# A change to a kernel

A Trainium2 kernel in raw Bass. Each change is traced through the code before it is run; then its result is given, and at the end why.

## The inputs

From the reference program:

~~~python
D_MODEL = 2048
BATCH = 1
SEQ = 256
DEPTH = 1
MIX_WIDTH = D_MODEL
DIFF_WIDTH = MIX_WIDTH // 2
MLA_WIDTH = MIX_WIDTH - DIFF_WIDTH
DH_DIFF = 64
DV_DIFF = 2 * DH_DIFF
H_DIFF = DIFF_WIDTH // DV_DIFF
QK_NOPE = 128
QK_ROPE = 64
QK_HEAD = QK_NOPE + QK_ROPE
V_MLA = 128
H_MLA = MLA_WIDTH // V_MLA
Q_LORA = 512
KV_LORA = 256
ROPE_THETA = 10000.0
D_FF = ((8 * D_MODEL + 3 * 256 - 1) // (3 * 256)) * 256
REL_BUCKETS = 32
REL_MAX_DIST = 128
Q_BLOCK = 128
EPS = 1e-6
Q_DIFF_COLS = H_DIFF * 2 * DH_DIFF
K_DIFF_COLS = H_DIFF * 2 * DH_DIFF
V_DIFF_COLS = H_DIFF * DV_DIFF
IN_COLS = Q_DIFF_COLS + K_DIFF_COLS + V_DIFF_COLS + Q_LORA + KV_LORA + QK_ROPE
MIX_WIDTH_2 = D_MODEL
GROUP_WIDTH = MIX_WIDTH_2 // 4
HEAD_DIM = 128
N_HEADS_PER_MIXER = GROUP_WIDTH // HEAD_DIM
CHUNK = 128
SHORT_CONV = 3
CONFORMER_CONV = 31
POOL_WINDOWS = (2, 4, 8, 16)
POOL_GROUP = GROUP_WIDTH // len(POOL_WINDOWS)
D_FF_2 = ((8 * D_MODEL // 3 + 255) // 256) * 256
PLE_DIM = 256
def setup_inputs(seed=0):
    out = dict(first_inputs(seed))
    for name, value in second_inputs(seed + 1).items():
        if name != "x":
            out[name + "_2"] = value
    return out
def setup_inputs(seed=0):
    import zlib
    import numpy as np
    out = dict(_drawn_inputs(seed))
    spreads = {}
    factors = {'g_norm1': 8.0,
     'g_q_diff': 8.0,
     'g_k_diff': 8.0,
     'lambda_vecs': 8.0,
     'g_subln': 24.021,
     'g_q_a': 8.0,
     'g_kv_a': 8.0,
     'g_q_mla': 8.0,
     'g_k_mla': 8.0,
     'g_norm2': 7.48,
     'sgu_ln_g_2': 49.6,
     'sgu_ln_b_2': 200.0,
     'sgu_b_2': 37.192,
     'cf_conv_b_2': 86.373,
     'cf_ln_g_2': 200.0,
     'cf_ln_b_2': 200.0,
     'norm_ple_g_2': 200.0,
     'norm_mix_g_2': 5.242,
     'pool_w_2': 3.689,
     'pool_scale_2': 8.0,
     'norm_ffn_g_2': 8.0,
     'p_2': 8.0,
     'w_ple_gate_2': 8.0,
     'w_ple_proj_2': 8.0}
    for name, (base, spread) in spreads.items():
        noise = np.random.default_rng([zlib.crc32(name.encode()), seed]).standard_normal(out[name].shape)
        drawn = base * np.exp(spread * noise) if base else spread * noise
        out[name] = __import__('jax').numpy.asarray(drawn.astype(out[name].dtype))
    for name, factor in factors.items():
        out[name] = (out[name] * factor).astype(out[name].dtype)
    return out
~~~

## The kernel

This version passes the check below. Parts that the changes do not touch are left out, as marked.

~~~python
import math
from contextlib import ExitStack
import concourse.bass as bass
import numpy as np
from concourse import mybir
F32 = mybir.dt.float32
F32R = mybir.dt.float32r
I32 = mybir.dt.int32
ALU = mybir.AluOpType
ACT = mybir.ActivationFunctionType
AX = mybir.AxisListType
P = 128
S = 256
TT = S // P
D = 2048
KT = D // P
NW = 512
PK = 2
UP = KT // PK
DFF = 5632
FFN_STEPS = DFF // NW
RAW, SPLIT = 6, 3
HEADS = 8
# ... lines 24 to 30 left out
EIGHTHS = 8
# ... lines 32 to 43 left out
AHEAD = SPLIT
GELU_C = math.sqrt(2.0 / math.pi)
CONF_TAPS, SHORT_TAPS = 31, 3
# ... lines 47 to 61 left out
def pool_matrices():
    s, t = np.arange(S)[:, None], np.arange(S)[None, :]
    out = []
    for w in POOL_WINDOWS:
        inside = ((s <= t) & (s > t - w)).astype(np.float64)
# ... lines 67 to 75 stand in the diff
        n += size
# ... lines 77 to 93 stand in the diff
LAT_TAIL = 832 - NW
def in1_piece(p):
    if p < UP * IN1_WOVEN:
        return p % IN1_WOVEN, p // IN1_WOVEN
    return p // UP, p % UP
def in1_end(r):
    return 1 + max(p for p in range(8 * UP) if in1_piece(p)[0] == r)
def in1_width(p):
# ... lines 102 to 108 stand in the diff
OUT2_PIECES = [(u, j) for first, end in ((0, 4), (4, 6), (6, 8)) for u in (0, 1) for j in range(first, end)] + \
# ... lines 110 to 117 stand in the diff
    return 4 + b % (3 if b < AUX["mix1"] else 4)
def aux_before(b):
    return next((k for k in range(b - 1, -1, -1) if aux_bank(k) == aux_bank(b)), None)
def build(nc, io):
    with ExitStack() as ctx:
        def sem(name):
            return ctx.enter_context(nc.semaphore(name))
        base = 16512
        def at(name, kb, shape, dt=F32):
            return nc.alloc_sbuf_tensor_at(name, shape, dt, offset=base + int(kb * 1024))
# ... lines 128 to 132 left out
        fm_hi = at("fm_hi", 68, [P, KT, S], F32R)
        fm_lo = at("fm_lo", 84, [P, KT, S], F32R)
        fm_t = at("fm_t", 84, [P, KT, S])
        gate = at("gate", 100, [P, D])
# ... lines 137 to 142 left out
        col_a, col_b, col_c = columns[:, 0:P], columns[:, P:P + 75], columns[:, 2 * P:2 * P + 4 * CONF_TAPS]
# ... lines 144 to 149 left out
        gain2 = at("gain2", 110.8125, [P, KT])
        shift2 = at("shift2", 110.875, [P, KT])
        unit_gain = at("unit_gain", 110.9375, [P, KT])
# ... lines 153 to 167 left out
        gate2 = at("gate2", 114, [P, D])
# ... lines 169 to 191 left out
        gate2_bias = at("gate2_bias", 122, [P, D])
# ... lines 193 to 199 left out
        mix_hi = at("mix_hi", 114, [P, KT, S], F32R)
        mix_lo = at("mix_lo", 162, [P, KT, S], F32R)
        z = at("z", 130, [P, TT, 4096])
        part = at("part", 16, [P, 2, 4, S])
# ... lines 204 to 211 left out
        sgu_rows = at("sgu_rows", 104, [P, 4, P])
        bn = at("bn", 106, [P, 8, 6])
        mean_var = at("mean_var", 106.25, [P, 8, 2])
# ... lines 215 to 224 stand in the diff
        ps = ctx.enter_context(nc.psum_tensor("ps", [P, 8, NW], F32))
        raw_landed = [sem(f"raw_landed{i}") for i in range(RAW)]
        hi_ready, lo_ready, pieces_used = sem("hi_ready"), sem("lo_ready"), sem("pieces_used")
        ada_landed = [sem(f"ada_landed{i}") for i in range(ADA)]
        ada_used, rows_ready, c_ready, ada_folded = sem("ada_used"), sem("rows_ready"), sem("c_ready"), sem("ada_folded")
        gated, h1_ready, lo_dve = sem("gated"), sem("h1_ready"), sem("lo_dve")
        unit_read, down_read = sem("unit_read"), sem("down_read")
        aux_filled, aux_drained = sem("aux_filled"), sem("aux_drained")
        stage_hi, stage_lo = sem("stage_hi"), sem("stage_lo")
        small_landed, x_landed, consts_ready = sem("small_landed"), sem("x_landed"), sem("consts_ready")
        gate_landed, bias_row_landed = [sem(f"gate_landed{i}") for i in range(ADA)], sem("bias_row_landed")
# ... lines 236 to 248 left out
        bias_used = sem("bias_used")
        tanh_done, hidden_ready, hidden_turned = sem("tanh_done"), sem("hidden_ready"), sem("hidden_turned")
        hid_hi_ready, hid_lo_ready = sem("hid_hi_ready"), sem("hid_lo_ready")
        out_landed = sem("out_landed")
        y_ready, sub_ready, sub_squared = sem("y_ready"), sem("sub_ready"), sem("sub_squared")
        pool_step, silu_step = sem("pool_step"), sem("silu_step")
        x_ready, x_cols, x_squared = sem("x_ready"), sem("x_cols"), sem("x_squared")
        block2_landed, sgu_masked, p_landed, final_landed = sem("block2_landed"), sem("sgu_masked"), sem("p_landed"), sem("final_landed")
        conf_ready, conf_padded, conf_centred = sem("conf_ready"), sem("conf_padded"), sem("conf_centred")
        sq_ready, conf_y, conf_silu = sem("sq_ready"), sem("conf_y"), sem("conf_silu")
        gelu_in, gelu_tanh, v_ready, su_ready = sem("gelu_in"), sem("gelu_tanh"), sem("v_ready"), sem("su_ready")
        short_ready, pooled_ready = sem("short_ready"), sem("pooled_ready")
# ... lines 261 to 266 stand in the diff
                for n, u in enumerate(order):
                    for j in range(UP):
                        p = FIRST[name] + n * UP + j
                        if name == "in2" and (n, j) == (0, RAW):
                            sp.wait_ge(x_cols, 4)
                            for dst, key in ((sgu_g, "sgu_ln_g_2"), (sgu_b, "sgu_ln_b_2")):
                                sp.dma_start(dst[:, :], bass.AP(io[key].tensor, 0, [[0, P], [1, NW]])).then_inc(block2_landed, 16)
                            sp.dma_start(sgu_rows[:, :, :], io["sgu_w_2"].rearrange("h t s -> t h s")).then_inc(block2_landed, 16)
                            sp.dma_start(pool_w[:, :, :], io["pool_w_2"].rearrange("g c d -> c g d")).then_inc(block2_landed, 16)
                            sp.dma_start(pool_m[:, :, :, :], io["pool_m"].rearrange("(t p) w s -> p t w s", p=P)).then_inc(block2_landed, 16)
                        piece(p, p % RAW, view, j, u)
            units("in2", io["w_in_2"], IN2_ORDER)
            for n, (u, j) in enumerate(OUT2_PIECES):
                p = FIRST["out2"] + n
# ... lines 281 to 293 stand in the diff
                sp.wait_ge(ready, n)
                sp.dma_start(out[:, t, h * 1024:(h + 1) * 1024], result[:, t, h * 1024:(h + 1) * 1024]).then_inc(out_landed, 16)
            sp.wait_ge(out_landed, 2 * TT * 16)
        def sp_ffn(sp, piece, name, g_view, u_view, d_view, between=None):
            f = FIRST[name]
            for m in range(2 * UP):
                if m == RAW and between:
                    between()
                piece(f + m, (f + m) % RAW, (g_view, u_view)[m // UP], m % UP, 0)
            with sp.Fori(0, FFN_STEPS - 1) as i:
                for m in range(24):
                    p = i * 24 + f + 16 + m
                    slot = (f + 16 + m) % RAW
                    if m < 16:
                        piece(p, slot, (g_view, u_view)[m // UP], m % UP, i + 1)
                    else:
                        d = m - 16
                        piece(p, slot, d_view, i * 2 + d % 2, d // 2)
            for d in range(8):
                p = f + 16 + 24 * (FFN_STEPS - 1) + d
                piece(p, p % RAW, d_view, (FFN_STEPS - 1) * 2 + d % 2, d // 2)
# ... lines 315 to 321 left out
        def _(sp):
            def piece(p, slot, view, j, u, width=NW):
                if not isinstance(p, int) or p >= RAW:
                    sp.wait_ge(pieces_used, p - RAW + 1)
                sp.dma_start(raw[:, slot, :, 0:width], weight_tile(view, u, j, width)).then_inc(raw_landed[slot], 16)
# ... lines 327 to 363 left out
            for h in range(HEADS):
                ada(ADA_FIRST[G_GATE] + 2 * h)
                ada(ADA_FIRST[G_GATE] + 2 * h + 1)
                if h + 2 < HEADS:
                    sp.wait_ge(bias_used, h + 1)
                    bias_load(h + 2)
            for k in range(HEADS + GATE2_RING):
                gate2_load(k)
# ... lines 372 to 384 stand in the diff
            f, o = FIRST["in2"], FIRST["out2"]
            following = [f + AHEAD + LATE]
            def his(end):
                splits(following[0], end)
                following[0] = end
            def squares_last(u):
                cols = slice(u * NW, (u + 1) * NW)
# ... lines 392 to 437 left out
            for k in range(2):
                act.wait_ge(aux_filled, AUX["pool_w"] + k + 1)
                for e in range(2):
                    g = 2 * k + e
                    last = act.activation(mix_part(3)[:, g, :], ps[:, aux_bank(AUX["pool_w"] + k), e * S:(e + 1) * S], ACT.Copy,
                                          scale=col_b[:, 48 + g:49 + g])
# ... lines 444 to 455 left out
            for k in range(2):
                act.wait_ge(aux_filled, AUX["su"] + k + 1)
                act.activation(mix_part(0)[:, 2 * k:2 * k + 2, :].rearrange("p k t -> p (k t)"), ps[:, aux_bank(AUX["su"] + k), :], ACT.Copy,
                               scale=0.5).then_inc(part_hi, 1)
# ... lines 460 to 466 left out
            act.activation(mix_part(1), part[:, 0, :, :], ACT.Copy).then_inc(part_hi, 1)
            his(o + 11)
            act.wait_ge(conf_y, 1)
            for b in range(4):
                last = act.activation(part[:, 1, b, :], conv[:, b, :], ACT.Tanh, scale=col_half[:, b:b + 1], bias=col_half[:, 4 + b:5 + b])
            last.then_inc(conf_silu, 1)
            his(o + 13)
            act.wait_ge(part_ready, 2)
# ... lines 475 to 486 stand in the diff
                    act.wait_ge(rstd_ready, 5)
                if u >= 2:
# ... lines 489 to 491 left out
                for t in range(TT):
                    if u == 3 and t == 0:
                        act.wait_ge(first_tile, 2)
                    elif u == 3:
                        act.wait_ge(pieces_used, PIECES)
# ... lines 497 to 503 left out
        def act_ffn(env, name, done, operand_while):
            act, split, splits, split_body = env
# ... lines 506 to 523 left out
            first = f + 2 * UP + AHEAD
# ... lines 525 to 531 left out
            hidden_hi(i + done + 1)
            gate_tanh(i, i * 24 + f + 24)
            split_body(i, first, 24, range(8, 20))
            hidden_hi(i + done + 2, last_hi, 0)
# ... lines 536 to 542 stand in the diff
        def _(act):
            def split(p, slot, hi_slot, rounds, width=NW):
                act.wait_ge(raw_landed[slot], rounds)
                if not isinstance(p, int) or p >= SPLIT:
                    act.wait_ge(pieces_used, p - SPLIT + 1)
                act.activation(w_hi[:, hi_slot, :, 0:width], raw[:, slot, :, 0:width], ACT.Copy).then_inc(hi_ready, 1)
            def splits(a, b, width=NW):
                for p in range(a, min(b, PIECES)):
                    split(p, p % RAW, p % SPLIT, 16 * (p // RAW + 1), width)
            def split_body(i, a, body, which):
                for m in which:
                    p = a + m
# ... lines 555 to 562 stand in the diff
                            last = act.activation(dst[:, kt, :], src, ACT.Copy, scale=scale)
                        else:
                            last = act.activation(dst[:, kt, :], src, ACT.Identity, scale=scale, bias=shift[:, kt:kt + 1])
                    last.then_inc(stage_hi, 1)
            def squares_x(before, u):
                act.wait_ge(x_cols, before + u + 1)
                cols = slice(u * NW, (u + 1) * NW)
# ... lines 570 to 572 left out
            def operand_while(p, unit_pieces, before, bank, gain, late=True, ahead=0):
                if not ahead:
                    splits(p + AHEAD, p + 2 * unit_pieces + AHEAD)
                for u in range(4):
                    squares_x(before, u)
                    following = p + (2 + u) * unit_pieces + AHEAD
                    if ahead and u == 0:
                        splits(following, following + 1)
                    if ahead and u == 3:
                        splits(p + 4 * unit_pieces + AHEAD + LATE, p + 4 * unit_pieces + AHEAD + LATE + ahead)
                    operand_hi(fm_hi, gain, 2 * u + 2, bank, 2 * u)
                    if u < 2:
                        splits(following + (ahead if u == 0 else 0), following + unit_pieces)
                    if u == 2 and late:
                        splits(p + 4 * unit_pieces + AHEAD, p + 4 * unit_pieces + AHEAD + LATE)
            def scale_second(q):
                act.activation(y[:, 0, q * NW:(q + 1) * NW], x[:, 0, q * NW:(q + 1) * NW], ACT.Copy,
                               scale=rstd[:, 0:1]).then_inc(y_scaled, 1)
# ... lines 591 to 719 left out
            for u in range(4):
                if u < 3:
                    splits(82 + 8 * u + AHEAD, 90 + 8 * u + AHEAD)
                cols = slice(u * NW, (u + 1) * NW)
                for t in range(TT):
# ... lines 725 to 738 stand in the diff
            rests(FIRST["in2"] + AHEAD, LO_MIX)
            pool.wait_ge(block2_landed, 5 * 16)
            pool.affine_select(out=sgu_rows[:, :, :], in_=sgu_rows[:, :, :], compare_op=ALU.is_ge, fill=0.0, base=0,
                               pattern=[[0, 4], [-1, P]], channel_multiplier=1).then_inc(sgu_masked, 1)
            pool.wait_ge(part_hi, 5)
# ... lines 744 to 755 stand in the diff
                half, steps = ROPE // 2, [0]
                def stepped(ins):
# ... lines 758 to 791 left out
            def rest(p, slot, hi_slot, width=NW):
                pool.wait_ge(hi_ready, p + 1)
                pool.tensor_tensor(w_lo[:, slot, :, 0:width], raw[:, slot, :, 0:width], w_hi[:, hi_slot, :, 0:width],
                                   ALU.subtract).then_inc(lo_ready, 1)
            def rests(a, b, width=NW):
                for p in range(a, min(b, PIECES)):
                    rest(p, p % RAW, p % SPLIT, width)
# ... lines 799 to 803 left out
            def ada(n):
# ... lines 805 to 808 left out
                pool.dma_start(ada_raw[:, n % ADA, :], io["w_ada"][n]).then_inc(ada_landed[n % ADA], 16)
# ... lines 810 to 813 left out
            pool.memset(unit_gain[:, :], 1.0).then_inc(consts_ready, 1)
            pool.wait_ge(pool_step, 1)
            pool.affine_select(out=ident[:, :], in_=ident[:, :], compare_op=ALU.not_equal, fill=1.0, base=0,
                               pattern=[[-1, P]], channel_multiplier=1).then_inc(consts_ready, 1)
# ... lines 818 to 823 stand in the diff
            dve, link, aux, rsqrt = env["dve"], env["link"], env["aux"], env["rsqrt"]
            mean_to_rstd, x_norm, operand_lo, copy_unit = env["mean_to_rstd"], env["x_norm"], env["operand_lo"], env["copy_unit"]
            f, o, lows = FIRST["in2"], FIRST["out2"], env["lows"]
# ... lines 827 to 971 left out
            conf = part[:, 1, :, :].rearrange("p k t -> p (k t)")
# ... lines 973 to 977 left out
            dve.scalar_tensor_tensor(mix_lo[:, 8:12, :].rearrange("p k t -> p (k t)"), conf, 0.5,
                                     mix_hi[:, 8:12, :].rearrange("p k t -> p (k t)"), ALU.mult, ALU.subtract).then_inc(part_lo, 1)
            for u in range(4):
# ... lines 981 to 990 stand in the diff
                if u:
# ... lines 992 to 1011 stand in the diff
                for t in range(TT):
                    e = emb_t[:, u % 2, t, :]
                    dve.wait_ge(emb_tanh, TT * u + t + 1)
                    link(dve.scalar_tensor_tensor(e, e, 1.0, emb[:, t, cols], ALU.add, ALU.mult))
                    if t == TT - 1:
                        dve.sem_inc(unit_read, 1)
                    dve.tensor_tensor(x[:, t, cols], x[:, t, cols], e, ALU.add).then_inc(x_cols, 1)
# ... lines 1019 to 1036 left out
        def dve_ffn(env, name, done, next_gain):
# ... lines 1038 to 1056 left out
            def add_down(m, d, end, pair=lambda d: 4 + 2 * (d % 2)):
                dve.wait_ge(pieces_used, end)
                cols = slice(d * NW, (d + 1) * NW)
                if not done:
                    for t in range(TT):
                        product = ps[:, pair(d) + t, :]
# ... lines 1063 to 1078 left out
            for d in range(4):
                add_down(i * 4 + 4 * done + d, d, i * 24 + f + 34 + 2 * d)
                if d == 1:
                    hidden_lo(i + done + 2, last_hi, last_lo, 0)
            f += 16 + 24 * (FFN_STEPS - 1)
            for d in range(4):
                m = 4 * (done + FFN_STEPS - 1) + d
# ... lines 1086 to 1093 stand in the diff
        @block.vector
        def _(dve):
            counts = {"step": 0, "aux": 0, "stage": OPERANDS["cq"], "low": LO_MIX}
            def link(ins):
                counts["step"] += 1
                ins.then_inc(step, 1)
                dve.wait_ge(step, counts["step"])
# ... lines 1101 to 1117 left out
            def norm_x():
                dve.wait_ge(sumsq_act, 5)
                link(dve.tensor_reduce(ssq[:, 0:2], x_sq.rearrange("p (t u) -> p t u", t=TT), AX.X, ALU.add))
                mean_to_rstd(2, D)
                dve.sem_inc(rstd_ready, 1)
                for q in range(4):
                    dve.tensor_scalar(y[:, 1, q * NW:(q + 1) * NW], x[:, 1, q * NW:(q + 1) * NW], rstd[:, 1:2], None,
                                      ALU.mult).then_inc(y_ready, 1)
# ... lines 1126 to 1133 left out
            def operand_lo(hi, lo, gain, banks, start=0):
                for k in range(start, banks):
                    bank = aux()
                    counts["stage"] += 1
                    dve.wait_ge(stage_hi, counts["stage"])
                    for kt in (2 * k, 2 * k + 1):
                        last = dve.scalar_tensor_tensor(lo[:, kt, :], bank[:, kt % 2 * S:(kt % 2 + 1) * S], gain[:, kt:kt + 1],
                                                        hi[:, kt, :], ALU.mult, ALU.subtract)
                    last.then_inc(stage_lo, 1)
                    dve.wait_ge(stage_lo, counts["stage"])
                    dve.sem_inc(aux_drained, 1)
            def h2_lo(k):
                bank = aux()
                counts["stage"] += 1
                dve.wait_ge(stage_hi, counts["stage"])
                if k >= 4:
                    dve.wait_ge(stage_lo, counts["stage"] - 4)
                for kt in (2 * k, 2 * k + 1):
                    last = dve.tensor_scalar(stage[:, k % 4, kt % 2 * S:(kt % 2 + 1) * S], bank[:, kt % 2 * S:(kt % 2 + 1) * S],
                                             gain2[:, kt:kt + 1], shift2[:, kt:kt + 1], ALU.mult, ALU.add)
                link(last)
                dve.sem_inc(aux_drained, 1)
                dve.tensor_tensor(fm_lo[:, 2 * k:2 * k + 2, :].rearrange("p k t -> p (k t)"), stage[:, k % 4, :],
                                  fm_hi[:, 2 * k:2 * k + 2, :].rearrange("p k t -> p (k t)"), ALU.subtract).then_inc(stage_lo, 1)
            def rest(p):
                slot, width = p % RAW, in1_width(p) if p < FIRST["q_b"] else NW
                dve.wait_ge(hi_ready, p + 1)
                dve.tensor_tensor(w_lo[:, slot, :, 0:width], raw[:, slot, :, 0:width], w_hi[:, p % SPLIT, :, 0:width],
                                  ALU.subtract).then_inc(lo_dve, 1)
# ... lines 1163 to 1171 left out
            def lows(end):
                for p in range(counts["low"], end):
                    rest(p)
                counts["low"] = max(counts["low"], end)
                if end == LO_POOL:
                    counts["low"] = LO_PLE
# ... lines 1178 to 1389 left out
            for s in range(2 * HEADS + 2):
# ... lines 1391 to 1410 left out
                if s in (13, 14):
                    t = s - 13
                    v = y[:, t, 0:1024].rearrange("p (h d) -> p h d", d=VW)
# ... lines 1414 to 1429 stand in the diff
                        gate2_piece(HEADS + k // 3)
# ... lines 1431 to 1436 stand in the diff
                        if t == 0:
                            dve.wait_ge(first_tile, 1)
                        else:
                            dve.wait_ge(pieces_used, end)
                        dve.tensor_tensor(evac2[:, t, :], ps[:, 2 * ((15 + u) % 2) + t, :], gate[:, cols], ALU.mult).then_inc(last_gated, 1)
                        dve.wait_ge(last_gated, t + 1)
                        dve.tensor_tensor(x[:, t, cols], x[:, t, cols], evac2[:, t, :], ALU.add).then_inc(x_ready, 1)
                    dve.wait_ge(x_ready, 5)
                    dve.sem_inc(unit_read, 1)
                    continue
                dve.wait_ge(pieces_used, end)
                for t in range(TT):
                    last = dve.tensor_tensor(evac2[:, t, :], ps[:, 2 * ((15 + u) % 2) + t, :], gate[:, u * NW:(u + 1) * NW], ALU.mult)
                last.then_inc(unit_read, 1)
                dve.wait_ge(unit_read, 16 + u)
                for t in range(TT):
# ... lines 1453 to 1472 stand in the diff
            pe, fill, turn_tiles, turn_y, product, unit, unit_by_tiles = (env[k] for k in ("pe", "fill", "turn_tiles", "turn_y", "product", "unit", "unit_by_tiles"))
            f = FIRST["in2"]
            def z_unit(n, part=None):
                if n == 0:
# ... lines 1477 to 1485 stand in the diff
                return lambda kt, t: tile[:, t, kt * P:(kt + 1) * P]
            def column_sums(tile):
# ... lines 1488 to 1490 left out
                last.then_inc(aux_filled, 1)
# ... lines 1492 to 1525 left out
            for t in range(TT):
# ... lines 1527 to 1530 left out
                last.then_inc(aux_filled, 1)
# ... lines 1532 to 1534 left out
            turn_tiles(2, token_tiles(work[:, 0, :].rearrange("p (t n) -> p t n", t=TT)))
            pe.wait_ge(su_ready, 1)
            turn_tiles(2, token_tiles(work[:, 1, :].rearrange("p (t n) -> p t n", t=TT)))
# ... lines 1538 to 1544 stand in the diff
            out_part(0, 2, range(4, 8))
            pe.wait_ge(unit_read, N_OUT1 + 8)
            turn_tiles(2, token_tiles(z[:, :, 1536:2048]))
# ... lines 1548 to 1556 left out
            env["turn_x"](4, 0)
            out_part(2, 18, range(4, 16))
# ... lines 1559 to 1591 stand in the diff
                pe.wait_ge(hidden_ready, n)
                for k in range(4):
# ... lines 1594 to 1597 left out
            def down(m, p, like, ds=range(4)):
                for d in ds:
                    pe.wait_ge(down_read, LEAD + m + d - 1)
# ... lines 1601 to 1622 left out
            pe.wait_ge(hid_lo_ready, done + FFN_STEPS)
            for d in range(4):
                if d >= 2:
                    pe.wait_ge(down_read, LEAD + m + d - 1)
                    env["turn_x"](8 if done else 0, d - 2)
# ... lines 1628 to 1635 stand in the diff
            def fill():
                b = counts["aux"]
                counts["aux"] += 1
# ... lines 1639 to 1642 left out
            def turn_tiles(banks, src, start=0):
                for k in range(start, banks):
                    bank = fill()
                    for e in range(2):
                        for t in range(TT):
                            last = pe.transpose(bank[:, e * S + t * P:e * S + (t + 1) * P], src(2 * k + e, t), ident[:, :])
                    last.then_inc(aux_filled, 1)
            def turn_y(n, start=0, banks=8):
                def src(kt, t):
                    if t == 0 and kt % 4 == 0:
                        pe.wait_ge(y_scaled, 4 * (n - 1) + kt // 4 + 1)
                        pe.wait_ge(y_ready, 4 * (n - 1) + kt // 4 + 1)
                    return y[:, t, kt * P:(kt + 1) * P]
                turn_tiles(banks, src, start)
            def product(hi, lo, kts, p, banks, width=NW, like=None, operand_after=None, mixers=False, part=None, tiles=range(TT)):
                like = p if like is None else like
                for kt in part or range(kts):
                    piece = like + kt // PK
# ... lines 1661 to 1663 left out
                    if kt % PK == 0:
                        if operand_after is not None:
                            pe.wait_ge(stage_lo, operand_after + kt // 2 + 1)
                        by_dve, count = low_count(piece)
# ... lines 1668 to 1676 left out
            def unit(r, hi, lo, kts, p, width=NW, operand_after=None, mixers=False, part=None):
                if r >= 2 and (part is None or part.start == 0):
                    pe.wait_ge(unit_read, r - 1)
                product(hi, lo, kts, p, (ps[:, 2 * (r % 2), :], ps[:, 2 * (r % 2) + 1, :]), width, None, operand_after, mixers, part)
            def unit_by_tiles(r, hi, lo, p, late):
                early = KT - PK * late
                unit(r, hi, lo, KT, p, part=range(0, early))
                banks = (ps[:, 2 * (r % 2), :], ps[:, 2 * (r % 2) + 1, :])
                product(hi, lo, KT, p, banks, part=range(early, KT), tiles=(0,)).then_inc(first_tile, 1)
                product(hi, lo, KT, p, banks, part=range(early, KT), tiles=(1,))
            def ada(n):
# ... lines 1688 to 1699 left out
                for q in range(4):
                    kt = 4 * m + q if group < EIGHTHS else m
# ... lines 1702 to 1711 left out
            def turn_columns(group):
                pe.wait_ge(rows_ready, group + 1)
                bank = fill()
                rows = mod_rows[:, group % 4, :] if group < G_SHIFT2 else half_rows[:, group - G_SHIFT2, :]
# ... lines 1716 to 1724 stand in the diff
                for q in range(4):
                    bank = fill()
                    pe.matmul(bank, ones[32 * q:32 * q + 1, :], row[32 * q:32 * q + 1, :], start=True, stop=True)\
                      .then_inc(aux_filled, 1)
            def turn_x(before, u):
# ... lines 1730 to 1733 left out
            def in1(p):
                r, j = in1_piece(p)
                bank, width = IN1_BANKS[r], in1_width(p)
                product(fm_hi, fm_lo, KT, p - j, (ps[:, bank, :], ps[:, bank + 1, :]), width, operand_after=OPERANDS["h1"],
                        part=range(PK * j, PK * j + PK))
# ... lines 1739 to 1879 left out
            for u in range(4):
                if u == 3:
                    unit_by_tiles(15 + u, fm_hi, fm_lo, FIRST["out1"] + UP * u, SPLIT)
                    continue
# ... lines 1884 to 1890 stand in the diff
WEIGHTS = ("w_in", "w_q_b", "w_kv_b", "w_out", "w_gate", "w_up", "w_down", "w_in_2", "w_out_2", "w_gate_2", "w_up_2", "w_down_2",
           "w_ple_proj_2", "w_ple_gate_2")
# ... lines 1893 to 1899 left out
    for first, end, part in ADA_GROUPS:
# ... lines 1901 to 1940 left out
    arrays, io, given = {}, {}, {}
# ... lines 1942 to 1949 left out
        io[name] = nc.dram_tensor(f"in_{name}", a.shape, F32, kind="ExternalInput").ap()
# ... lines 1951 to 1954 left out
~~~

## The check

Each version is built for the chip and then run in the instruction-level simulator with its race detector on. The run must end, and the outputs must be finite and agree with the reference within bounds. A version can fail by a data race, a semaphore race, a deadlock, NaN or inf, wrong values, a read of memory that it has not written, or a refusal by the build. The simulator fills memory that was never written with NaN and refuses most reads of bytes that still belong to an earlier tile.

## Change 1, to the kernel above

~~~diff
--- before.py
+++ after.py
@@ -67,9 +67,9 @@
         out.append(inside / np.minimum(t + 1, w) - (s == t))
     return np.stack(out, axis=1).astype(np.float32)
 def stages():
-    sizes = (("in1", 8 * UP), ("q_b", 3 * 2), ("kv_b", 4), ("out1", 4 * UP),
+    sizes = (("in1", 8 * UP), ("q_b", 3 * 2), ("kv_b", 4), ("out1", 4 * UP), ("ple_p", 4),
              ("ffn1", FFN_STEPS * (2 * UP + 4 * 2)), ("in2", 8 * UP), ("out2", 4 * UP),
-             ("ffn2", FFN_STEPS * (2 * UP + 4 * 2)), ("ple_p", 4), ("ple_g", 4 * UP))
+             ("ffn2", FFN_STEPS * (2 * UP + 4 * 2)), ("ple_g", 4 * UP))
     first, n = {}, 0
     for name, size in sizes:
         first[name] = n
@@ -77,17 +77,16 @@
     return first, n
 FIRST, PIECES = stages()
 LO_DVE = FIRST["ffn1"] + UP
-LO_MIX, LO_POOL, LO_PLE = FIRST["in2"] + 6, FIRST["ffn2"] + UP, FIRST["ple_p"]
+LO_MIX, LO_POOL, LO_PLE = FIRST["in2"] + 6, FIRST["ffn2"] + UP, FIRST["ple_g"] + 6
+LOW_RANGES = ((FIRST["ple_p"], True), (FIRST["ffn1"], False), (LO_DVE, True), (LO_MIX, False), (LO_POOL, True), (LO_PLE, False),
+              (PIECES, True))
 def low_count(p):
-    if p < LO_DVE:
-        return True, p + 1
-    if p < LO_MIX:
-        return False, p + 1 - LO_DVE
-    if p < LO_POOL:
-        return True, LO_DVE + p + 1 - LO_MIX
-    if p < LO_PLE:
-        return False, LO_MIX - LO_DVE + p + 1 - LO_POOL
-    return True, LO_DVE + LO_POOL - LO_MIX + p + 1 - LO_PLE
+    start, counts = 0, {True: 0, False: 0}
+    for end, by_dve in LOW_RANGES:
+        if p < end:
+            return by_dve, counts[by_dve] + p + 1 - start
+        counts[by_dve] += end - start
+        start = end
 IN1_ORDER = (6, 7, 0, 1, 2, 3, 4, 5)
 IN1_WOVEN = 3
 IN1_BANKS = (0, 2, 4, 2, 0, 2, 0, 2)
@@ -102,7 +101,8 @@
     return LAT_TAIL if in1_piece(p)[0] == 1 else NW
 IN2_ORDER = (5, 6, 7, 0, 1, 2, 4, 3)
 N_SMALL = 3
-N_OUT1, N_OUT2 = 19, 31
+N_OUT1, N_OUT2 = 23, 35
+N_PLE = 19
 MIX_ORDER = (3, 0, 1, 2)
 LATE, LATE_TILES = 1, 4
 MIX_TILES = [4 * g + k for g in MIX_ORDER for k in range(4)]
@@ -110,8 +110,8 @@
     [(u, j) for u in (2, 3) for j in range(UP)]
 OUT2_ENDS = (14, 16, 24, 32)
 LEAD = 4
-AUX = {"cols": (2, 9, 10, 11, 12, 13, 14, 15, 19, 20), "cq": 16, "ckv": 18, "mix1": 21, "gate": 29, "h2": 33, "gate2": 41, "in2": 45, "conf": 53, "pool": 56, "pool_w": 58, "su": 64, "ffn2": 70, "p": 78, "ple": 79}
-OPERANDS = {"h1": 0, "cq": 8, "ckv": 10, "mix1": 11, "h2": 19}
+AUX = {"cols": (2, 9, 10, 11, 12, 13, 14, 15, 19, 20), "cq": 16, "ckv": 18, "mix1": 21, "gate": 29, "p": 33, "gate2": (34, 35, 40, 41), "h2": (36, 37, 38, 39, 42, 43, 44, 45), "in2": 46, "conf": 54, "pool": 57, "pool_w": 59, "su": 65, "ffn2": 71, "ple": 79}
+OPERANDS = {"h1": 0, "cq": 8, "ckv": 10, "mix1": 11, "p": 19, "h2": 20, "in2": 28, "ffn2": 36, "ple": 44}
 def aux_bank(b):
     if b in AUX["cols"][:EIGHTHS]:
         return 6
@@ -215,10 +215,12 @@
         pool_m = at("pool_m", 197, [P, TT, 4, S])
         sgu_wt = at("sgu_wt", 186.75, [P, 4, P])
         pool_w = at("pool_w", 205, [P, 4, P])
-        p_rows = at("p_rows", 198, [P, TT, S])
-        p_hi = at("p_hi", 200, [P, 2, S], F32R)
-        p_lo = at("p_lo", 202, [P, 2, S], F32R)
-        emb = at("emb", 130, [P, TT, D])
+        p_rows = at("p_rows", 201, [P, TT, S])
+        p_hi = at("p_hi", 203, [P, 2, S], F32R)
+        p_lo = at("p_lo", 205, [P, 2, S], F32R)
+        emb_first = at("emb_first", 162, [P, TT, D])
+        emb = at("emb", 178, [P, TT, D])
+        emb_kept = nc.dram_tensor("emb_kept", (P, TT, D), F32, kind="Internal").ap()
         emb_t = at("emb_t", 146, [P, 2, TT, NW])
         final_g = at("final_g", 100, [P, D])
         result = at("result", 154, [P, TT, D])
@@ -261,6 +263,7 @@
         part_ready, part_hi, part_lo = sem("part_ready"), sem("part_hi"), sem("part_lo")
         tap_done, emb_tanh = sem("tap_done"), sem("emb_tanh")
         last_act, last_dve, first_tile, last_gated = sem("last_act"), sem("last_dve"), sem("first_tile"), sem("last_gated")
+        emb_spilled, emb_landed = sem("emb_spilled"), sem("emb_landed")
         block = ctx.enter_context(nc.Block())
         def sp_block2(sp, piece):
             def units(name, view, order):
@@ -281,13 +284,10 @@
                 piece(p, p % RAW, io["w_out_2"], MIX_TILES[j * PK] // PK, u)
             def before_ffn2():
                 sp.wait_ge(x_cols, 8)
-                sp.dma_start(p_rows[:, :, :], io["p_2"].rearrange("b (t p) c -> p (b t) c", p=P)
-                             if len(io["p_2"].shape) == 3 else io["p_2"].rearrange("(t p) c -> p t c", p=P)).then_inc(p_landed, 16)
+                sp.wait_ge(emb_spilled, 16)
+                sp.dma_start(emb[:, :, :], emb_kept).then_inc(emb_landed, 16)
                 sp.dma_start(final_g[:, :], bass.AP(io["final_norm_g_2"].tensor, 0, [[0, P], [1, D]])).then_inc(final_landed, 16)
             sp_ffn(sp, piece, "ffn2", io["w_gate_2"], io["w_up_2"], io["w_down_2"], before_ffn2)
-            for u in range(4):
-                p = FIRST["ple_p"] + u
-                piece(p, p % RAW, io["w_ple_proj_2"], 0, u)
             units("ple_g", io["w_ple_gate_2"], range(4))
             out = io["out"].rearrange("b (t p) d -> p (b t) d", p=P)
             for t, h, ready, n in ((1, 0, last_dve, 1), (0, 0, last_act, 1), (1, 1, last_dve, 2), (0, 1, last_dve, 3)):
@@ -372,13 +372,22 @@
                 if k == GATE2_RING:
                     sp.wait_ge(ada_used, ada_steps(ADA_PIECES))
                     sp.dma_start(gate[:, :], bass.AP(io["b_ada"].tensor, 2 * D, [[0, P], [1, D]])).then_inc(bias_row_landed, 16)
+            sp.wait_ge(bias_used, HEADS)
+            sp.dma_start(p_rows[:, :, :], io["p_2"].rearrange("b (t p) c -> p (b t) c", p=P)
+                         if len(io["p_2"].shape) == 3 else io["p_2"].rearrange("(t p) c -> p t c", p=P)).then_inc(p_landed, 16)
             for m in range(RAW, 4 * UP):
                 weights(FIRST["out1"] + m)
                 if m % 3 == 0 and 9 <= m <= 21:
                     gate2_load(HEADS + m // 3)
             sp.wait_ge(gate2_used, KT)
             sp.dma_start(gate2_bias[:, :], bass.AP(io["b_ada"].tensor, 5 * D, [[0, P], [1, D]])).then_inc(bias_row_landed, 16)
-            sp_ffn(sp, piece, "ffn1", io["w_gate"], io["w_up"], io["w_down"])
+            for u in range(4):
+                p = FIRST["ple_p"] + u
+                piece(p, p % RAW, io["w_ple_proj_2"], 0, u)
+            def keep_embedding():
+                sp.wait_ge(unit_read, N_PLE + 4)
+                sp.dma_start(emb_kept, emb_first[:, :, :]).then_inc(emb_spilled, 16)
+            sp_ffn(sp, piece, "ffn1", io["w_gate"], io["w_up"], io["w_down"], keep_embedding)
             sp_block2(sp, piece)
         def act_block2(env, operand_hi, squares_x, operand_while):
             act, split, splits, split_body = env
@@ -475,12 +484,10 @@
             act.activation(mix_part(2), part[:, 1, :, :], ACT.Copy, scale=0.5).then_inc(part_hi, 1)
             his(o + 2 * UP + AHEAD)
             operand_while(FIRST["out2"], UP, 4, AUX["ffn2"], col_b[:, 0:16], ahead=1)
-            operand_hi(p_hi, unit_gain, 1, AUX["p"])
             act_ffn(env, "ffn2", FFN_STEPS, operand_while)
-            splits(FIRST["ple_p"] + AHEAD, FIRST["ple_g"] + AHEAD)
             g = FIRST["ple_g"]
             for u in range(4):
-                splits(g + UP * u + AHEAD, g + UP * (u + 1) + AHEAD)
+                splits(g + UP * u + AHEAD + (LATE if u == 0 else 0), g + UP * (u + 1) + AHEAD)
                 if u < 3:
                     act.wait_ge(pieces_used, g + UP * (u + 1))
                 if u == 0:
@@ -536,7 +543,7 @@
             split_body(i, first, 24, range(20, 24))
             p = f + 16 + 24 * (FFN_STEPS - 1)
             if done:
-                operand_while(p, 2, 8, AUX["ple"], col_b[:, 16:32], False)
+                operand_while(p, 2, 8, AUX["ple"], col_b[:, 16:32])
             else:
                 operand_while(p, 2, 0, AUX["in2"], col_a[:, 112:128])
         @block.scalar
@@ -555,8 +562,9 @@
                     split(i * body + p, p % RAW, p % SPLIT, i * (16 * (body // RAW)) + 16 * (p // RAW + 1))
             def operand_hi(dst, gain, banks, first_bank, start=0, shift=None):
                 for k in range(start, banks):
-                    act.wait_ge(aux_filled, first_bank + k + 1)
-                    bank = ps[:, aux_bank(first_bank + k), :]
+                    b = first_bank + k if isinstance(first_bank, int) else first_bank[k]
+                    act.wait_ge(aux_filled, b + 1)
+                    bank = ps[:, aux_bank(b), :]
                     for kt in (2 * k, 2 * k + 1):
                         src, scale = bank[:, kt % 2 * S:(kt % 2 + 1) * S], gain[:, kt:kt + 1]
                         if shift is None:
@@ -725,14 +733,35 @@
                     act.wait_ge(x_ready, u + 1 + (t if u == 3 else 0))
                     last = act.activation(y[:, t, cols], x[:, t, cols], ACT.Square, accum_out=x_sq[:, 4 * t + u:4 * t + u + 1])
                 last.then_inc(sumsq_act, 1)
+                if u == 1:
+                    operand_hi(p_hi, unit_gain, 1, AUX["p"])
+            def embedding_unit(u):
+                act.wait_ge(pieces_used, FIRST["ple_p"] + u + 1)
+                for t in range(TT):
+                    last = act.activation(emb_first[:, t, u * NW:(u + 1) * NW], ps[:, 2 * ((N_PLE + u) % 2) + t, :], ACT.Copy, scale=0.5)
+                last.then_inc(unit_read, 1)
+            f = FIRST["ffn1"]
+            embedding_unit(0)
+            splits(FIRST["ple_p"] + AHEAD, f)
+            splits(f, f + 1)
             act.wait_ge(rstd_ready, 2)
             scale_second(0)
             scale_second(1)
-            operand_hi(fm_hi, gain2, 4, AUX["h2"], shift=shift2)
+            embedding_unit(1)
+            operand_hi(fm_hi, gain2, 2, AUX["h2"], shift=shift2)
+            splits(f + 1, f + 2)
+            embedding_unit(2)
             scale_second(2)
+            operand_hi(fm_hi, gain2, 3, AUX["h2"], 2, shift2)
+            embedding_unit(3)
+            splits(f + 2, f + 3)
+            operand_hi(fm_hi, gain2, 4, AUX["h2"], 3, shift2)
             scale_second(3)
-            splits(FIRST["ffn1"] + AHEAD, FIRST["ffn1"] + 2 * AHEAD)
-            operand_hi(fm_hi, gain2, 8, AUX["h2"], 4, shift2)
+            splits(f + AHEAD, f + AHEAD + 1)
+            operand_hi(fm_hi, gain2, 6, AUX["h2"], 4, shift2)
+            splits(f + AHEAD + 1, f + AHEAD + 2)
+            operand_hi(fm_hi, gain2, 8, AUX["h2"], 6, shift2)
+            splits(f + AHEAD + 2, f + 2 * AHEAD)
             act_ffn(act_ffn_env, "ffn1", 0, operand_while)
             act_block2(act_ffn_env, operand_hi, squares_x, operand_while)
         def pool_block2(pool, rests, rest_loop):
@@ -744,12 +773,13 @@
             pool.wait_ge(part_lo, 2)
             pool.tensor_tensor(mix_lo[:, 4:8, :], part[:, 0, :, :], mix_hi[:, 4:8, :], ALU.subtract).then_inc(part_lo, 1)
             pool_ffn(rests, rest_loop, "ffn2", LO_POOL - FIRST["ffn2"])
+            rests(FIRST["ple_g"] + AHEAD, LO_PLE)
         def pool_ffn(rests, rest_loop, name, first):
             f = FIRST[name]
             rests(f + first, f + 16 + AHEAD)
             rest_loop(f + 16 + AHEAD, FFN_STEPS - 1, 24)
             p = f + 16 + 24 * (FFN_STEPS - 1)
-            rests(p + AHEAD, min(p + UP + AHEAD, LO_PLE) if name == "ffn2" else p + UP + AHEAD)
+            rests(p + AHEAD, p + UP + AHEAD)
         @block.gpsimd
         def _(pool):
             def mla_operands():
@@ -818,6 +848,7 @@
             for n in range(ADA, ADA_FIRST[G_GATE]):
                 ada(n)
             mla_operands()
+            rests(FIRST["ple_p"], FIRST["ffn1"])
             pool_ffn(rests, rest_loop, "ffn1", LO_DVE - FIRST["ffn1"])
             pool_block2(pool, rests, rest_loop)
         def dve_block2(env):
@@ -981,10 +1012,10 @@
                 lows(o + OUT2_ENDS[u] + 2)
                 dve.wait_ge(pieces_used, o + OUT2_ENDS[u])
                 for t in range(TT):
-                    last = dve.tensor_tensor(x[:, t, u * NW:(u + 1) * NW], ps[:, 2 * ((27 + u) % 2) + t, :],
+                    last = dve.tensor_tensor(x[:, t, u * NW:(u + 1) * NW], ps[:, 2 * ((N_OUT2 - 4 + u) % 2) + t, :],
                                              x[:, t, u * NW:(u + 1) * NW], ALU.add)
                 last.then_inc(unit_read, 1)
-                dve.wait_ge(unit_read, 28 + u)
+                dve.wait_ge(unit_read, N_OUT2 - 3 + u)
                 dve.sem_inc(x_cols, 1)
                 if u == 1:
                     lows(o + OUT2_ENDS[1] + AHEAD + 1)
@@ -992,20 +1023,13 @@
                     operand_lo(fm_hi, fm_lo, col_b[:, 0:16], 2 * u, 2 * u - 2)
             lows(FIRST["ffn2"] + AHEAD + 2)
             operand_lo(fm_hi, fm_lo, col_b[:, 0:16], 8, 6)
-            operand_lo(p_hi, p_lo, unit_gain, 1)
             lows(FIRST["ffn2"] + 6)
             x_norm(2)
             lows(LO_POOL)
             dve_ffn(env, "ffn2", FFN_STEPS, col_b[:, 16:32])
-            for u in range(4):
-                lows(LO_PLE + u + AHEAD)
-                dve.wait_ge(pieces_used, FIRST["ple_p"] + u + 1)
-                for t in range(TT):
-                    last = dve.tensor_scalar(emb[:, t, u * NW:(u + 1) * NW], ps[:, 2 * ((N_OUT2 + u) % 2) + t, :], 0.5, None, ALU.mult)
-                last.then_inc(unit_read, 1)
-            lows(FIRST["ple_g"] + AHEAD)
             x_norm(3)
             dve.wait_ge(final_landed, 16)
+            dve.wait_ge(emb_landed, 16)
             for u in range(4):
                 cols = slice(u * NW, (u + 1) * NW)
                 lows(min(FIRST["ple_g"] + UP * (u + 1) + AHEAD, PIECES))
@@ -1086,8 +1110,6 @@
                 add_down(m, d, f + 2 * d + 2, lambda d: 2 * ((d + 1) % 2))
                 dve.wait_ge(down_read, LEAD + m + 1)
                 dve.sem_inc(x_cols, 1)
-                if done and d >= 2:
-                    env["lows"](LO_PLE + 2 * d - 3)
                 if d:
                     env["operand_lo"](fm_hi, fm_lo, next_gain, 2 * d, 2 * d - 2)
             env["operand_lo"](fm_hi, fm_lo, next_gain, 8, 6)
@@ -1414,16 +1436,16 @@
                     dve.tensor_tensor(v, v, spread(8 * t, VW), ALU.mult).then_inc(sub_ready, 1)
             operand_lo(fm_hi, fm_lo, gsub, 8)
             following = FIRST["out1"] + AHEAD
-            def add_gate(row, bias_row, landed):
+            def add_gate(row, bias_row, landed, parts=range(4)):
                 dve.wait_ge(bias_row_landed, landed)
-                for q in range(4):
+                for q in parts:
                     bank = aux()
                     dve.tensor_tensor(row[:, q * NW:(q + 1) * NW], bank, bias_row[:, q * NW:(q + 1) * NW], ALU.add)\
                        .then_inc(aux_drained, 1)
                 dve.wait_ge(aux_drained, counts["aux"])
             for u in range(4):
                 end = FIRST["out1"] + UP * (u + 1)
-                for p in range(following, min(end + AHEAD, FIRST["ffn1"])):
+                for p in range(following, min(end + AHEAD, FIRST["ple_p"])):
                     rest(p)
                     k = p - FIRST["out1"] - AHEAD
                     if k % 3 == 2 and HEADS + k // 3 < KT:
@@ -1431,6 +1453,8 @@
                 following = end + AHEAD
                 if u == 0:
                     add_gate(gate, gate, 16)
+                if u == 2:
+                    operand_lo(p_hi, p_lo, unit_gain, 1)
                 if u == 3:
                     cols = slice(u * NW, (u + 1) * NW)
                     for t in range(TT):
@@ -1453,20 +1477,22 @@
                     last = dve.tensor_tensor(x[:, t, u * NW:(u + 1) * NW], x[:, t, u * NW:(u + 1) * NW], evac2[:, t, :], ALU.add)
                 last.then_inc(x_ready, 1)
                 dve.wait_ge(x_ready, u + 1)
+            norm_x()
+            add_gate(gate2, gate2_bias, 32, range(0, 2))
+            h2_lo(0)
             rest(FIRST["ffn1"])
-            norm_x()
-            h2_lo(0)
-            for k in range(1, AHEAD):
+            h2_lo(1)
+            rest(FIRST["ffn1"] + 1)
+            h2_lo(2)
+            h2_lo(3)
+            rest(FIRST["ffn1"] + 2)
+            add_gate(gate2, gate2_bias, 32, range(2, 4))
+            for k in range(4, UP):
+                if k % 2 == 0:
+                    rest(FIRST["ffn1"] + AHEAD + k // 2 - 2)
+                h2_lo(k)
+            for k in range(AHEAD + 2, UP):
                 rest(FIRST["ffn1"] + k)
-                h2_lo(k)
-            h2_lo(AHEAD)
-            for k in range(AHEAD, 2 * AHEAD):
-                rest(FIRST["ffn1"] + k)
-            for k in range(AHEAD + 1, UP):
-                h2_lo(k)
-                if k >= UP - 2:
-                    rest(FIRST["ffn1"] + k)
-            add_gate(gate2, gate2_bias, 32)
             dve_ffn(env, "ffn1", 0, col_a[:, 112:128])
             dve_block2(env)
         def pe_block2(env, counts):
@@ -1477,9 +1503,9 @@
                     pe.wait_ge(down_read, LEAD + 4 * FFN_STEPS - 1)
                     b = 2 * (N_OUT1 % 2)
                     banks = (ps[:, b, :], ps[:, b + 1, :])
-                    product(fm_hi, fm_lo, KT, f, banks, operand_after=27, part=range(LATE_TILES))
+                    product(fm_hi, fm_lo, KT, f, banks, operand_after=OPERANDS["in2"], part=range(LATE_TILES))
                     env["turn_x"](0, 3)
-                    product(fm_hi, fm_lo, KT, f, banks, operand_after=27, part=range(LATE_TILES, KT))
+                    product(fm_hi, fm_lo, KT, f, banks, operand_after=OPERANDS["in2"], part=range(LATE_TILES, KT))
                     return
                 unit(N_OUT1 + n, fm_hi, fm_lo, KT, f + UP * n, part=part)
             def token_tiles(tile):
@@ -1538,7 +1564,7 @@
             z_unit(7, range(8, KT))
             o = FIRST["out2"]
             def out_part(u, first, part):
-                unit(27 + u, mix_hi, mix_lo, KT, o + first - part.start // PK, mixers=True, part=part)
+                unit(N_OUT2 - 4 + u, mix_hi, mix_lo, KT, o + first - part.start // PK, mixers=True, part=part)
             out_part(0, 0, range(0, 4))
             pe.wait_ge(tap_done, 4 * CONF_TAPS)
             column_sums(conv)
@@ -1559,33 +1585,27 @@
             env["turn_x"](4, 1)
             out_part(3, 24, range(0, 16))
             env["turn_x"](4, 2)
-            pe_ffn(env, "ffn2", FFN_STEPS, N_OUT2, AUX["ple"], 35)
-            for u in range(4):
-                unit(N_OUT2 + u, p_hi, p_lo, 2, FIRST["ple_p"] + u, operand_after=43 if u == 0 else None)
-            for u in range(4):
-                if u == 3:
-                    unit_by_tiles(N_OUT2 + 4 + u, fm_hi, fm_lo, FIRST["ple_g"] + UP * u, SPLIT)
-                    continue
-                unit(N_OUT2 + 4 + u, fm_hi, fm_lo, KT, FIRST["ple_g"] + UP * u, operand_after=44 if u == 0 else None)
+            pe_ffn(env, "ffn2", FFN_STEPS, N_OUT2, AUX["ple"], OPERANDS["ffn2"])
+            g, after = FIRST["ple_g"], OPERANDS["ple"]
+            pe.wait_ge(down_read, LEAD + 2 * 4 * FFN_STEPS - 1)
+            unit(N_OUT2, fm_hi, fm_lo, KT, g, operand_after=after, part=range(LATE_TILES))
+            env["turn_x"](8, 3)
+            unit(N_OUT2, fm_hi, fm_lo, KT, g + LATE_TILES // PK, operand_after=after + LATE_TILES // PK, part=range(LATE_TILES, KT))
+            for u in range(1, 3):
+                unit(N_OUT2 + u, fm_hi, fm_lo, KT, g + UP * u)
+            unit_by_tiles(N_OUT2 + 3, fm_hi, fm_lo, g + UP * 3, SPLIT)
         def pe_ffn(env, name, done, units, aux_before, operand_after):
             pe, product = env["pe"], env["product"]
             f = FIRST[name]
             def gate_first():
-                banks, early = (ps[:, 0, :], ps[:, 1, :]), range(LATE_TILES if done else 6)
+                banks, early = (ps[:, 0, :], ps[:, 1, :]), range(LATE_TILES)
                 pe.wait_ge(unit_read, units)
-                if not done:
-                    product(fm_hi, fm_lo, KT, f, banks, NW, f, operand_after, part=range(0, 2))
-                    env["turn_y"](2, 2, 4)
-                product(fm_hi, fm_lo, KT, f, banks, NW, f, operand_after, part=early if done else range(2, 6))
+                product(fm_hi, fm_lo, KT, f, banks, NW, f, operand_after, part=early)
                 if done:
                     env["turn_x"](4, 3)
-                    pe.wait_ge(p_landed, 16)
-                    env["turn_tiles"](1, lambda kt, t: p_rows[:, t, kt * P:(kt + 1) * P])
                 else:
                     env["turn_y"](2, 4, 8)
                 product(fm_hi, fm_lo, KT, f, banks, NW, f, operand_after, part=range(early.stop, KT))
-                if not done:
-                    env["sum_gate2"]()
             def up(p, like):
                 product(fm_hi, fm_lo, KT, p, (ps[:, 2, :], ps[:, 3, :]), NW, like)
             def turn_hidden(n, bank=4):
@@ -1628,8 +1648,6 @@
                 b = 2 * ((d + 1) % 2)
                 product(last_hi, last_lo, 4, p + 2 * d, (ps[:, b, :], ps[:, b + 1, :]), NW, p + 2 * d)
             env["turn_x"](8 if done else 0, 2)
-            if done:
-                env["turn_x"](8, 3)
         @block.tensor
         def _(pe):
             counts = {"aux": 0}
@@ -1716,9 +1734,9 @@
                 for b in range(4):
                     last = pe.transpose(bank[:, b * P:(b + 1) * P], rows[:, b * P:(b + 1) * P], ident[:, :])
                 last.then_inc(aux_filled, 1)
-            def sum_gate2():
+            def sum_gate2(parts):
                 pe.wait_ge(gate2_used, KT)
-                for q in range(4):
+                for q in parts:
                     bank = fill()
                     pe.matmul(bank, ones[:, :], gate2[:, q * NW:(q + 1) * NW], start=True, stop=True).then_inc(aux_filled, 1)
             def spread_gate(row):
@@ -1884,7 +1902,19 @@
                 unit(15 + u, fm_hi, fm_lo, KT, FIRST["out1"] + UP * u, operand_after=OPERANDS["mix1"] if u == 0 else None)
                 if u == 0:
                     spread_gate(gate_rows)
+                if u == 1:
+                    pe.wait_ge(p_landed, 16)
+                    turn_tiles(1, lambda kt, t: p_rows[:, t, kt * P:(kt + 1) * P])
+            def embedding_unit(u):
+                unit(N_PLE + u, p_hi, p_lo, 2, FIRST["ple_p"] + u, operand_after=OPERANDS["p"] if u == 0 else None)
+            embedding_unit(0)
+            embedding_unit(1)
+            sum_gate2(range(0, 2))
             turn_y(2, 0, 2)
+            embedding_unit(2)
+            embedding_unit(3)
+            turn_y(2, 2, 4)
+            sum_gate2(range(2, 4))
             pe_ffn(pe_env, "ffn1", 0, N_OUT1, AUX["in2"], OPERANDS["h2"])
             pe_block2(pe_env, counts)
 CONSTANTS = {"pool_m": pool_matrices}
~~~

### Trace

1. The diff in order.
- `stages`: `ple_p` (4 pieces) moves before `ffn1`. `LOW_RANGES` and `low_count` are rewritten; `N_OUT1` is 23, `N_OUT2` is 35 and `N_PLE` is 19. `AUX` and `OPERANDS` are renumbered.
- SBUF: `p_rows` 201, `p_hi` 203, `p_lo` 205, `emb_first` 162, `emb` 178, plus DRAM `emb_kept`. New semaphores are `emb_spilled` and `emb_landed`.
- SP: `p_rows` loads after `bias_used`, and the `ple_p` pieces come before `ffn1`. The spill happens in `ffn1` and the reload in `ffn2`.
- ACT: `p_hi`, four `embedding_unit`s that increment `unit_read`, reordered splits, and list-valued `first_bank`.
- Pool: `rests(ple_p, ffn1)` and an extended tail up to `LO_PLE`.
- DVE: `p_lo` at u == 2, a split `add_gate`, reordered `h2_lo` and `rest`, and the embedding block removed.
- PE: the `p` transpose, embedding units, a split `sum_gate2`, and a `ple_g` first unit in two parts around `turn_x(8, 3)`.

2. Piece numbers. in1 0, q_b 64, kv_b 70, out1 74, ple_p 106, ffn1 110, in2 374, out2 438, ffn2 470, ple_g 734, PIECES 766. ACT's out1 loop ends with `splits(101, 109)`, followed by 109, 110, 111, 112, 113, 114, 115. The order of `hi_ready` is unbroken.

3. Low parts. DVE does pieces up to 105, then 110, 111, 112, 113, 114 and 115 to 117, eight in all, matching `LO_DVE` = 118. Pool does 106 to 109, then 118 to 379. In `ffn2` it does 478 to 736, then `rests(737, 740)`. DVE's `lows` jumps to `LO_PLE` = 740. `low_count` gives the same order on both engines, so this closes.

4. Aux banks. The PE fills gate 29–32, p 33, gate2 34–35, h2 36–39, gate2 40–41, h2 42–45. DVE's `aux()` order is gate, p, `add_gate` of two, `h2_lo(0..3)`, `add_gate` of two, `h2_lo(4..7)`. These agree. Then in2 starts at 46, ffn2 at 71 and ple at 79, one higher than before until the old p slot at 78 is absorbed.

5. Operand stages. `stage_lo` counts h1 1–8, cq/ckv to 11, mix1 to 19, p to 20, h2 to 28, in2 to 36, ffn2 to 44, ple to 52. The old literals 27 and 35 become 28 and 36, and ple stays at 44. The last printed producer is `operand_lo(..., 8, 6)` in `dve_ffn` of ffn2. Its last increment brings the semaphore to 52, and the ple_g stage has no further operand.

6. Does the new out1 tail deadlock? DVE's u == 2 `operand_lo(p_hi...)` needs ACT's u == 1 `operand_hi`. That follows `splits(93, 101)`, whose last piece needs `pieces_used` 98, the end of out1 unit 2. That unit needs rests up to 97, which DVE issues before `operand_lo` in u == 2. Rest 100 needs split 100, which waits on `raw_landed` and on the PE. No cycle. The embedding units need `unit_read` 18, 19, 20 and 21. ACT supplies 20 and 21 before it waits for anything later on the PE. `fill` 40 needs 36 drained, and `h2_lo(0)` precedes it. This closes.

7. Is `unit_read` ordered across engines? DVE gives the 19th increment: `dve.wait_ge(x_ready, 5)`, `dve.sem_inc(unit_read, 1)`. ACT's first embedding increment follows its own wait on `x_ready` 5 and `pieces_used` 107. PE unit 19 waits only for `unit_read` 18. ACT's wait on `rstd_ready` 2, which would order it behind DVE's increment, comes after `embedding_unit(0)`. So nothing printed orders the two increments, and PE unit 20's wait for 19 can be met by either. The bank data itself is safe, because ACT saw `x_ready` 5, after both reads of banks 0 and 1. This stays open as a possible semaphore race.

8. Memory. `pool_m` (197–205) and `pool_w` (205–207) overlap the new `p_*` buffers but load only after `x_cols` 4, past `ffn1`'s end. `mix_lo` (162–178) overlaps `emb_first`. The spill is queued in `ffn1`, but SP's wait on `emb_spilled` comes only before the reload. `mix_lo` is written from in2 on, and no printed wait on that path names `emb_spilled`. In time the spill, queued at ffn1's seventh piece, is far ahead. The gap is only a possible race, and left-out lines could order it. Other tenants of 178–194 and 201–207, apart from `sgu_wt` at 186.75, are in left-out lines. The top, 16512 + 207·1024 = 228480 bytes, is below 229376.

9. Banks of the later units. 23 and 35 keep the parity of 19 and 31. `N_OUT2 - 4 + u` is 31 + u, and DVE waits for 32 + u after its own increment. This closes.

10. The ple_g first unit. The two calls are `unit(N_OUT2, ..., g, operand_after=after, part=range(LATE_TILES))` and `unit(N_OUT2, ..., g + LATE_TILES // PK, operand_after=after + LATE_TILES // PK, part=range(LATE_TILES, KT))`. Is `part` relative or absolute? In `product`: `for kt in part or range(kts)`, `piece = like + kt // PK`, and `unit` passes `like=None`, so `like = p`. kt is absolute. The neighbours agree: `z_unit(0)` passes the plain `f` and `OPERANDS["in2"]` for both parts, and `out_part` subtracts `part.start // PK`.

11. Running it with g = 734 and after = 44. Part one: kt 0 and 2 use pieces 734 and 735 and wait for `stage_lo` 45 and 46. Part two has p = 736 and operand_after = 46. kt = 4 gives piece 738, where 736 is wanted. The wait is `stage_lo >= 46 + 2 + 1` = 49, where 47 is wanted. kt = 10 waits for 52, which is reachable. kt = 12 waits for 46 + 6 + 1 = 53, and kt = 14 for 54.

12. By step 5 `stage_lo` ends at 52. DVE has only `x_norm(3)`, `lows`, the embedding arithmetic and the final norm left. Its first product read waits on the PE through `emb_tanh`, or its `lows` wait on splits that need `pieces_used`. Nothing printed can raise `stage_lo` to 53. Could the PE stop earlier? Piece 738's split needs `pieces_used` 736, which the first two pieces give, so the PE reaches the stage wait or stalls sooner. Either way it hangs. If it did proceed, the weights would be the wrong pieces.

13. Weighing. The double offset in the ple_g unit makes the PE wait for 53 on a semaphore that stops at 52, on every schedule. The `unit_read` increments of step 7 lie earlier in the run but are only a possible report, since DVE's increment comes well ahead in time. The spill ordering in step 8 is also only possible. The forecast is a hang in the last stage, with a semaphore race as the alternative.

Verdict before the run: it deadlocks (chance of passing: 3 in 100).

### Result

The version failed with a semaphore race.

~~~text
SemaphoreRace: Activation (I-1849) increments semaphore 120:unit_read from 19 to 20 and is not ordered after PE (I-8405)'s wait for it >= 19, which can be met by DVE (I-4613) (incremented it to 19) and also by this update: on hardware the wait may pass after either.
~~~

## Trying a fix

Step 7 names this fault: Activation I-1849 makes `unit_read` 20 in `embedding_unit(0)`, unordered against DVE I-4613's 19 and PE I-8405's wait. ACT must wait for `N_PLE` first. The patch also removes step 11's doubled offset and closes step 8's spill gap.

~~~diff
--- before.py
+++ after.py
@@ -279,4 +279,5 @@
                             sp.dma_start(pool_m[:, :, :, :], io["pool_m"].rearrange("(t p) w s -> p t w s", p=P)).then_inc(block2_landed, 16)
                         piece(p, p % RAW, view, j, u)
+            sp.wait_ge(emb_spilled, 16)
             units("in2", io["w_in_2"], IN2_ORDER)
             for n, (u, j) in enumerate(OUT2_PIECES):
@@ -742,4 +743,5 @@
                 last.then_inc(unit_read, 1)
             f = FIRST["ffn1"]
+            act.wait_ge(unit_read, N_PLE)
             embedding_unit(0)
             splits(FIRST["ple_p"] + AHEAD, f)
@@ -1591,5 +1593,5 @@
             unit(N_OUT2, fm_hi, fm_lo, KT, g, operand_after=after, part=range(LATE_TILES))
             env["turn_x"](8, 3)
-            unit(N_OUT2, fm_hi, fm_lo, KT, g + LATE_TILES // PK, operand_after=after + LATE_TILES // PK, part=range(LATE_TILES, KT))
+            unit(N_OUT2, fm_hi, fm_lo, KT, g, operand_after=after, part=range(LATE_TILES, KT))
             for u in range(1, 3):
                 unit(N_OUT2 + u, fm_hi, fm_lo, KT, g + UP * u)
~~~

DVE reaches 19 without needing ACT's embedding work, so the new wait orders increment 20 without a cycle. The last unit then uses pieces 736 to 741 and `stage_lo` 47 to 52. The spill finishes before any `in2` piece is queued, and SP issued it earlier. No count or space total moves. The remaining risk is another tenant of `emb_first` or the `p_*` buffers in left-out lines, or an unseen race after the first one. A pass is likelier than not. Chance of passing: 77 in 100.

The patched version passed the check.

The check passes, so the patched version shows no race and no hang; it was not run on a chip. The wait before `embedding_unit(0)` cures the fault and keeps the change. The forecast's "The last unit then uses pieces 736 to 741" is false: these are the second part of the first `ple_g` unit. Its "ACT must wait for `N_PLE` first" is too strict: by step 7, ACT's wait on `rstd_ready` 2 would also put `embedding_unit(0)` behind DVE's increment if it came first (not run). The added wait for `emb_spilled` was not tested alone, and its need rests on step 8's open question.

## Why change 1 failed

A wait for at least a count may be met by any engine's increment. An increment that the wait did not count but that could also meet it is safe only when it is ordered after the wait, or after the increments that the wait counted. Before the change the increments of `unit_read` around `out1` came from DVE, in its own order.

By the code only the checker objects. `unit(20)` overwrites banks 0 and 1. DVE's two reads of them precede its `x_ready` increments through `last_gated`, and ACT has already seen `x_ready` 5. ACT itself reads banks 2 and 3, and `unit(21)`, which overwrites those, waits for 20, which needs both increments. An early pass therefore touches no live data (not run).

The trace in hindsight. Step 7 left its finding "open as a possible semaphore race", and step 13 ranked it below the hang "since DVE's increment comes well ahead in time". The detector asks whether an order exists, not which order is likely, and step 7 had already shown that no printed wait gives one. `embedding_unit(0)` also runs long before `ple_g`, so the race is met first.

Step 8 leans on the same timing argument for the spill into `emb_kept`. The patched version orders it with a wait.

The hang of steps 10 to 12 recounts correctly, but it was never run: the race stopped the check first, and the patched version, whose run ended, no longer has the doubled offset.

To carry over. When a change gives a counting semaphore a second incrementing engine, check for each wait that every increment it does not count is ordered after that wait or after the increments that it counts. Order behind the data alone does not give this, and neither does likely timing. A race met earlier in the run is reported before a hang further on.
